# A change to a kernel

A Trainium2 kernel in Tile. Each change is traced through the code before it is run; then its result is given, and at the end why.

## The inputs

From the reference program:

~~~python
D_MODEL = 1024
BATCH = 1
SEQ = 512
DEPTH = 1
DEC_BATCH = 1
DEC_SEQ = 64
PAST_LEN = 128
CHUNK = 64
Q_BLOCK = 128
ROPE_THETA = 10000.0
NORM_EPS = 1e-6
NEG_INF = -1e30
MIX_WIDTH = D_MODEL
DIFF_HEADS = 4
DIFF_HEAD_DIM = 64
DIFF_WIDTH = DIFF_HEADS * 2 * DIFF_HEAD_DIM
MLA_HEADS = 4
MLA_Q_LORA = 256
MLA_KV_LORA = 128
MLA_NOPE = 128
MLA_ROPE = 64
MLA_V = 128
MLA_WIDTH = MLA_HEADS * MLA_V
MLA_SCALE = (MLA_NOPE + MLA_ROPE) ** -0.5
OFF_DQ = 0
OFF_DK = OFF_DQ + DIFF_WIDTH
OFF_DV = OFF_DK + DIFF_WIDTH
OFF_CQ = OFF_DV + DIFF_WIDTH
OFF_CKV = OFF_CQ + MLA_Q_LORA
OFF_KR = OFF_CKV + MLA_KV_LORA
IN_COLS = OFF_KR + MLA_ROPE
D_FF = 2816
CONV_W = 3
kernel_name = "hymba_diff_mla_convffn_stream_step"
_drawn_inputs = setup_inputs
def setup_inputs(seed: int = 0) -> dict:
    key = jax.random.key(seed)
    ks = jax.random.split(key, 32)
    f32 = jnp.float32
    def nrm(k, shape, scale=1.0):
        return jax.random.normal(k, shape, f32) * scale
    def gain(k, shape):
        return 1.0 + 0.05 * jax.random.normal(k, shape, f32)
    return {
        "x_prompt": nrm(ks[0], (BATCH, SEQ, D_MODEL)),
        "x_sample": nrm(ks[1], (DEC_BATCH, DEC_SEQ, D_MODEL)),
        "cache_diff_k": nrm(ks[2], (DEPTH, DEC_BATCH, PAST_LEN, DIFF_HEADS, 2, DIFF_HEAD_DIM)),
        "cache_diff_v": nrm(ks[3], (DEPTH, DEC_BATCH, PAST_LEN, DIFF_HEADS, 2 * DIFF_HEAD_DIM)),
        "cache_mla_ckv": nrm(ks[4], (DEPTH, DEC_BATCH, PAST_LEN, MLA_KV_LORA)),
        "cache_mla_krope": nrm(ks[5], (DEPTH, DEC_BATCH, PAST_LEN, MLA_ROPE)),
        "state_conv": nrm(ks[6], (DEPTH, DEC_BATCH, CONV_W - 1, D_FF)),
        "g_attn": gain(ks[7], (DEPTH, D_MODEL)),
        "w_in": nrm(ks[8], (DEPTH, D_MODEL, IN_COLS), D_MODEL ** -0.5),
        "lambda_q1": nrm(ks[9], (DEPTH, DIFF_HEAD_DIM), 0.1),
        "lambda_k1": nrm(ks[10], (DEPTH, DIFF_HEAD_DIM), 0.1),
        "lambda_q2": nrm(ks[11], (DEPTH, DIFF_HEAD_DIM), 0.1),
        "lambda_k2": nrm(ks[12], (DEPTH, DIFF_HEAD_DIM), 0.1),
        "g_diff_sub": gain(ks[13], (DEPTH, 2 * DIFF_HEAD_DIM)),
        "g_q_lora": gain(ks[14], (DEPTH, MLA_Q_LORA)),
        "w_q_b": nrm(ks[15], (DEPTH, MLA_Q_LORA, MLA_HEADS * (MLA_NOPE + MLA_ROPE)), MLA_Q_LORA ** -0.5),
        "g_kv_lora": gain(ks[16], (DEPTH, MLA_KV_LORA)),
        "w_kv_b": nrm(ks[17], (DEPTH, MLA_KV_LORA, MLA_HEADS * (MLA_NOPE + MLA_V)), MLA_KV_LORA ** -0.5),
        "w_out": nrm(ks[18], (DEPTH, MIX_WIDTH, D_MODEL), MIX_WIDTH ** -0.5),
        "g_ffn": gain(ks[19], (DEPTH, D_MODEL)),
        "w_up": nrm(ks[20], (DEPTH, D_MODEL, 2 * D_FF), D_MODEL ** -0.5),
        "w_conv": nrm(ks[21], (DEPTH, CONV_W, D_FF), CONV_W ** -0.5),
        "b_conv": nrm(ks[22], (DEPTH, D_FF), 0.01),
        "w_down": nrm(ks[23], (DEPTH, D_FF, D_MODEL), D_FF ** -0.5),
        "g_final": gain(ks[24], (D_MODEL,)),
    }
def setup_inputs(seed=0):
    import zlib
    import numpy as np
    out = dict(_drawn_inputs(seed))
    spreads = {}
    factors = {'lambda_q1': 18.539,
     'lambda_k1': 36.357,
     'g_q_lora': 8.0,
     'b_conv': 8.0,
     'lambda_q2': 8.0,
     'lambda_k2': 8.0}
    for name, (base, spread) in spreads.items():
        noise = np.random.default_rng([zlib.crc32(name.encode()), seed]).standard_normal(out[name].shape)
        drawn = base * np.exp(spread * noise) if base else spread * noise
        out[name] = __import__('jax').numpy.asarray(drawn.astype(out[name].dtype))
    for name, factor in factors.items():
        out[name] = (out[name] * factor).astype(out[name].dtype)
    return out
~~~

## The kernel

This version passes the check below. Parts that the changes do not touch are left out, as marked.

~~~python
import math
from contextlib import ExitStack
import numpy as np
import concourse.bacc as bacc
import concourse.bass as bass
import concourse.tile as tile
from concourse import mybir
from concourse._compat import with_exitstack
from concourse.bass_utils import run_bass_kernel_spmd
F32 = mybir.dt.float32
F32R = mybir.dt.float32r
AF = mybir.ActivationFunctionType
ALU = mybir.AluOpType
AX = mybir.AxisListType
P = 128
D = 1024
KD = D // P
SEQ = 512
DEC = 64
PAST = 128
T = SEQ + DEC
TK = SEQ + PAST + DEC
HEADS = 4
DFF = 2816
NJ = DFF // P
EPS = 1e-6
NEG = -1e30
LAM0 = 0.8 - 0.6 * math.exp(0.0)
MSCALE = 192.0 ** -0.5
DSCALE = 64.0 ** -0.5
GRP = ((0, 256), (256, 320))
SEGS = (4, 4, 4, 3, 3, 4)
GAPS = ((1.0, 1.0, 1.0), (1.2, 1.2, 1.2), (0.8, 1.2, 1.2), (0.9, 0.9, 0.9), (0.8, 1.1, 1.1), (0.9, 1.0, 0.9))
NORM_STEPS = (3, 1, 4, 2)
ROPE_STEPS, KEY_STEPS, ROW_STEPS, FIRST_WEIGHTS = 2, 4, 3, 3
SPLIT_EVERY = {"V1": 3, "U1": 2, "KR": 2, "CKV": 3, "QU": 3, "U0": 2}
# ... lines 37 to 50 stand in the diff
V_N = 160
@with_exitstack
def stream_step(ctx: ExitStack, tc: tile.TileContext, i, o):
    nc = tc.nc
    sb = ctx.enter_context(tc.tile_pool(name="sb", bufs=1))
    attention = ExitStack()
    att = attention.enter_context(tc.tile_pool(name="att", bufs=1))
    ps = ctx.enter_context(tc.tile_pool(name="ps", bufs=1, space=bass.MemoryType.PSUM))
    def psum(tag, name):
        return ps.tile([P, 512], F32, tag=tag, bufs=PS_BUFS[tag], name=name)
    def tmp(name, shape=(P, 580), tag="t", bufs=4, dt=F32):
        pool = att if tag in ATTENTION_TAGS else sb
        return pool.tile(list(shape), dt, tag=tag, bufs=bufs, name=name)
    def small(name, n, tag="sm"):
        return sb.tile([P, n], F32, tag=tag, bufs=16 if tag == "sm" else 8, name=name)
    def tt(out, a, b, op, eng=None):
        (eng or nc.vector).tensor_tensor(out=out, in0=a, in1=b, op=op)
    def stt(out, a, s, b, op0, op1):
        nc.vector.scalar_tensor_tensor(out=out, in0=a, scalar=s, in1=b, op0=op0, op1=op1)
# ... lines 70 to 81 stand in the diff
            if parts == 1 and raw is None:
                self.load()
        def load(self, part=0):
            c = self.cols[part]
            nc.sync.dma_start(out=self.raw[:, c], in_=self.src[:, c])
        def split_hi(self, part):
            c = self.cols[part]
            nc.scalar.copy(out=self.hi[:, c], in_=self.raw[:, c])
        def split_lo(self, part, eng=None):
            c = self.cols[part]
            tt(self.lo[:, c], self.raw[:, c], self.hi[:, c].bitcast(F32), ALU.subtract, eng)
        def split(self, part=0, eng=None):
            self.split_hi(part)
            self.split_lo(part, eng)
            return self
    def mm3(out, w, wcols, x, xcols, k, first, last):
        wh, wl = w.hi[:, wcols], w.lo[:, wcols]
        xh, xl = x[0][k][:, xcols], x[1][k][:, xcols]
        nc.tensor.matmul(out, lhsT=wh, rhs=xh, start=first, stop=False)
        nc.tensor.matmul(out, lhsT=wh, rhs=xl, start=False, stop=False)
        nc.tensor.matmul(out, lhsT=wl, rhs=xh, start=False, stop=last)
    def gemm(out, w, woff, x, ks, xcols, m=P):
        for n, k in enumerate(ks):
            mm3(out, w, slice(woff + n * m, woff + (n + 1) * m), x, xcols, k,
                n == 0, n == len(ks) - 1)
    def quarters(name, dt=F32R):
        tiles = [att.tile([P, 4, T], dt, tag="X", bufs=4, name=f"{name}{n}") for n in range(2)]
        return [tiles[k // 4][:, k % 4] for k in range(KD)], tiles
    vec = sb.tile([P, V_N], F32, tag="vec", name="vec")
    ident = sb.tile([P, P], F32, tag="ident", name="ident")
    ones = sb.tile([P, P], F32, tag="ones", name="ones")
    mhalf = sb.tile([P, 1], F32, tag="mhalf", name="mhalf")
    nc.vector.memset(ones, 1.0)
    nc.vector.memset(mhalf, -0.5)
    def rsqrt_small(out, ms):
        tt(out, ms, mhalf[:ms.shape[0]].broadcast_to(list(ms.shape)), ALU.pow, nc.gpsimd)
    def sum_cols(sqs, cn, tag):
        pc = psum(tag, "ncol")
# ... lines 120 to 125 left out
    def rsqrt_cols(pc, cn, n, out=None):
# ... lines 127 to 129 left out
        if full < nt:
            nc.gpsimd.memset(ms[:, full:nt], 1.0)
            nc.vector.tensor_scalar(out=ms[:cn - full * P, full:nt], in0=pc[:cn - full * P, full:nt],
                                    scalar1=1.0 / n, scalar2=EPS, op0=ALU.mult, op1=ALU.add)
        nc.vector.tensor_scalar(out=ms[:, :full], in0=pc[:, :full], scalar1=1.0 / n, scalar2=EPS,
                                op0=ALU.mult, op1=ALU.add)
        rc = out if out is not None else small("rc", nt, "sn")
        rsqrt_small(rc[:, :nt], ms)
        return rc
    def spread(rc, c0, cn, tag="acc"):
        pb = psum(tag, "rbc")
        for n in range(0, cn, P):
            w, t = min(P, cn - n), (c0 + n) // P
            nc.tensor.transpose(out=pb[:, n:n + w], in_=rc[:w, t:t + 1].broadcast_to([w, P]),
                                identity=ident[:w, :w])
        return pb
# ... lines 146 to 150 left out
    spin = psum("T", "spin")
# ... lines 152 to 155 left out
    xall = sb.tile([P, KD + KD * T], F32, tag="X3", name="xraw")
    g_attn = xall[:, :KD]
    xraw = xall[:, KD:].rearrange("p (k t) -> p k t", k=KD)
    pieces = [slice(0, 256), slice(256, 512), slice(512, 1024)]
    w_k = [Weights(i["w_in"][n], 1024, f"wk{n}", pieces) for n in range(2)]
    w_q = [Weights(i["w_in"][2 + n], 1024, f"wq{n}", 2) for n in range(2)]
    def load_x(c0, c1):
        nc.sync.dma_start(out=xall[:, c0:c1], in_=i["xT"][:, c0:c1])
    def load_tile(k):
        load_x(KD + k * T, KD + (k + 1) * T)
    load_x(0, KD + GRP[1][0])
    w_k[0].load(0)
    w_k[1].load(0)
    load_x(KD + GRP[1][0], KD + T)
# ... lines 170 to 182 left out
    nc.sync.dma_start(out=vec, in_=i["vec"])
# ... lines 184 to 186 left out
    for name in ("cos", "sin"):
        raw = tmp(name, (P, T), tag="cs", bufs=2)
        nc.sync.dma_start(out=raw, in_=i[name])
        cs.append(raw)
    lraw = tmp("lraw", (P, 256), tag="ob", bufs=3)
    nc.sync.dma_start(out=lraw, in_=i["lam"])
    sqt = sb.tile([P, KD, T], F32, tag="M", bufs=2, name="sqt")
    kacc = {(g, n): psum(tag, f"kacc{n}")
            for (g, n), tag in zip(((0, 0), (0, 1), (1, 0), (1, 1)), ("acc", "acc", "acc", "S"))}
    def x_hi(k, c):
        nc.scalar.activation(out=xh[k][:, c], in_=xraw[:, k, c], func=AF.Copy, scale=g_attn[:, k:k + 1])
    def x_lo(k, c):
        stt(xl[k][:, c], xraw[:, k, c], g_attn[:, k:k + 1], xh[k][:, c].bitcast(F32), ALU.mult, ALU.subtract)
    def square(k):
        if k in ACT_SQUARES:
            nc.scalar.activation(out=sqt[:, k, :], in_=xraw[:, k, :], func=AF.Square)
        else:
            tt(sqt[:, k, :], xraw[:, k, :], xraw[:, k, :], ALU.mult, nc.gpsimd)
            if k != POOL_SQUARES[0]:
                square_add(POOL_SQUARES[0], k, nc.gpsimd)
    def square_add(k, m, eng=None):
        tt(sqt[:, k, :], sqt[:, k, :], sqt[:, m, :], ALU.add, eng)
    def k_step(k, g):
        c0, cn = GRP[g]
        wc = slice(k * P, (k + 1) * P)
        xc = slice(c0, c0 + cn)
        outs = [kacc[g, n][:, :cn] for n in range(2)]
        for n in range(2):
            nc.tensor.matmul(outs[n], lhsT=w_k[n].hi[:, wc], rhs=xh[k][:, xc], start=(k == 0), stop=False)
        for n in range(2):
            nc.tensor.matmul(outs[n], lhsT=w_k[n].hi[:, wc], rhs=xl[k][:, xc], start=False, stop=False)
        for n in range(2):
            nc.tensor.matmul(outs[n], lhsT=w_k[n].lo[:, wc], rhs=xh[k][:, xc], start=False,
                             stop=(k == KD - 1))
    A, B = (slice(c0, c0 + cn) for c0, cn in GRP)
    full = slice(0, T)
# ... lines 223 to 234 left out
    for k in range(1, KD):
# ... lines 236 to 250 left out
    for k in ACT_SQUARES[1:]:
        if k + 2 >= KD:
            square_add(0, k)
    square_add(0, POOL_SQUARES[0])
    for part in range(2):
        w_q[1].split(part)
    r_col = sb.tile([P, 5], F32, tag="rcol", name="r_col")
    r_bc = att.tile([P, T], F32, tag="r", name="r_bc")
    tabs = [tmp(name + "r", tag="rtab", bufs=2) for name in ("cos", "sin")]
    def norm_steps():
        rsqrt_cols(sum_cols([sqt[:, 0, :]], T, "T"), T, D, r_col)
        yield ROW_STEPS
        for c0, cn in GRP:
            pb = spread(r_col, c0, cn, "T")
            nc.scalar.copy(out=r_bc[:, c0:c0 + cn], in_=pb[:, :cn])
            yield 1
        for c0, cn in GRP:
            for n in range(2):
                tt(tabs[n][:, c0:c0 + cn], cs[n][:, c0:c0 + cn], r_bc[:, c0:c0 + cn], ALU.mult)
    nlam = sb.tile([P, 1], F32, tag="nlam", name="nlam")
    gsub = sb.tile([P, 1], F32, tag="gsub", name="gsub")
    def lam_gain():
        lv = lraw.rearrange("p (a b d) -> p a b d", a=2, b=2)
        lprod = tmp("lprod", (P, 2, 64), tag="rd", bufs=2)
        tt(lprod, lv[:, :, 0, :], lv[:, :, 1, :], ALU.mult)
        lsum = small("lsum", 2)
        nc.vector.tensor_reduce(out=lsum, in_=lprod, axis=AX.X, op=ALU.add)
        lexp = small("lexp", 2)
        nc.scalar.activation(out=lexp, in_=lsum, func=AF.Exp)
        tt(nlam, lexp[:, 1:2], lexp[:, 0:1], ALU.subtract)
        nc.vector.tensor_scalar(out=nlam, in0=nlam, scalar1=-LAM0, scalar2=None, op0=ALU.add)
        nc.vector.tensor_scalar(out=gsub, in0=vec[:, V_GS:V_GS + 1], scalar1=1.0 - LAM0, scalar2=None,
                                op0=ALU.mult)
    qkT = sb.tile([P, HEADS, T + TK], F32, tag="X3", name="qkT")
# ... lines 285 to 289 left out
    def rope_evac(pa, c0, cn, ctab, stab, scale):
        out = []
        for tab in (ctab, stab):
            pr = tmp("pr", (P, 320), tag="rp", bufs=4)
            if scale is None:
                tt(pr[:, :cn], pa[:, :cn], tab[:, c0:c0 + cn], ALU.mult)
            else:
                stt(pr[:, :cn], pa[:, :cn], scale, tab[:, c0:c0 + cn], ALU.mult, ALU.mult)
            out.append(pr)
        return out
    def steps(out, w, woff, x, ks, xcols, m=P):
        ks = list(ks)
        cost = 6 * (xcols.stop - xcols.start) / 2400
        for n, k in enumerate(ks):
            mm3(out, w, slice(woff + n * m, woff + (n + 1) * m), x, xcols, k,
# ... lines 305 to 307 left out
    def rotate(cos_sin, st, c0, cn, eng):
        (ac, as_), (bc, bs) = cos_sin
        tt(st[0][:, c0:c0 + cn], ac[:, :cn], bs[:, :cn], ALU.subtract, eng)
        tt(st[1][:, c0:c0 + cn], bc[:, :cn], as_[:, :cn], ALU.add, eng)
    def store_pair(st, pair, is_k):
        for n in range(2):
            for hm in range(4):
                h, m = 2 * pair + hm // 2, hm % 2
                rows = slice(64 * m + 32 * n, 64 * m + 32 * n + 32)
                dst = kT[rows, h, 0:T] if is_k else qT[rows, h, :]
                nc.sync.dma_start(out=dst, in_=st[n][32 * hm:32 * hm + 32, :T])
            if is_k:
                nc.sync.dma_start(out=o["kd"][2 * pair + n], in_=st[n][:, :T])
    def rope_scale(is_k):
        return None if is_k else DSCALE
    def held_pair(accs, is_k):
        st = [tmp(f"st{n}") for n in range(2)]
# ... lines 325 to 329 left out
    def qk_pair(ws, is_k):
        st = [tmp(f"st{n}") for n in range(2)]
# ... lines 332 to 348 left out
    def values(wv, half):
        hc = slice(half * 256, half * 256 + 256)
        for t in range(5):
            acc = psum("acc", "pv")[:, :256]
            for k in range(KD):
                wh = wv[k // 4].hi[:, (k % 4) * 256:(k % 4) * 256 + 256]
                wl = wv[k // 4].lo[:, (k % 4) * 256:(k % 4) * 256 + 256]
# ... lines 356 to 365 left out
            else:
                dst = vd[:DEC, 5, hc]
# ... lines 368 to 373 left out
    mixd = sb.tile([P, 2, HEADS, T], F32R, tag="M", bufs=2, name="mixd")
# ... lines 375 to 380 left out
        p = att.tile([P, 512], F32, tag="P", bufs=4, name="p")
# ... lines 382 to 396 left out
    class Block:
# ... lines 398 to 400 left out
        def finish(self):
            return None
    class DiffBlock(Block):
        def __init__(self, h, b, head):
            self.h, self.b, self.head, self.nk = h, b, head, P * (b + 1)
# ... lines 406 to 417 left out
        def combine(self):
            p0, p1 = self.p
# ... lines 420 to 431 left out
        def finish(self):
            if self.b == 3:
                h = self.h
                return diff_norm(self.head["O"], 4, self.head["sums"],
                                 [(mixd[:, 0, h, 0:SEQ], mixd[:, 1, h, 0:SEQ], slice(0, SEQ))])
    class DiffSample(DiffBlock):
        masked = False
        def __init__(self, pair):
            self.pair, self.b, self.head, self.nk = pair, 0, {}, PAST + DEC
# ... lines 441 to 454 left out
        def finish(self):
            hs = [2 * self.pair + e for e in range(2)]
            return diff_norm(self.head["O"], 1, self.head["sums"][:, 0:1],
                             [(mixd[:, 0, h, SEQ:T], mixd[:, 1, h, SEQ:T], slice(64 * e, 64 * e + 64))
                              for e, h in enumerate(hs)])
    def diff_norm(O, n, sums, store):
# ... lines 461 to 470 left out
        rn = small("orn", n)
# ... lines 472 to 480 left out
        for hi, lo, cols in store:
# ... lines 482 to 484 left out
    lat = sb.tile([P, 2 * (2 * T + TK)], F32R, tag="M", bufs=2, name="lat")
# ... lines 486 to 489 left out
    class Latent:
        def __init__(self, n, gcol):
            self.n, self.gcol = n, gcol
            self.raws = []
# ... lines 494 to 525 left out
        nc.scalar.copy(out=hi, in_=src)
# ... lines 527 to 609 left out
        for c0, cn, dst in ((0, SEQ, knp), (SEQ, PAST + DEC, kns)):
# ... lines 611 to 625 left out
    class LatentBlock(Block):
        def __init__(self, h, b, head):
            self.h, self.b, self.head, self.nk = h, b, head, P * (b + 1)
            self.c0 = P * (b % 2)
# ... lines 630 to 635 left out
        def begin(self):
            S = psum("S", "Sm")
# ... lines 638 to 658 left out
        def finish(self):
            if self.b % 2:
                return latent_out(self.head["O"], self.h, *GRP[self.b // 2])
    def latent_out(O, h, c0, cn):
        if "mixm" not in lw:
            lw["mixm"] = sb.tile([P, 2, HEADS, T], F32R, tag="M", bufs=2, name="mixm")
        hi, lo = (lw["mixm"][:, n, h, c0:c0 + cn] for n in range(2))
        ob = tmp("omb", (P, 320), tag="ob", bufs=3)
        nc.scalar.copy(out=ob[:, :cn], in_=O[:, :cn])
        yield
        nc.scalar.copy(out=hi, in_=ob[:, :cn])
        yield
        tt(lo, ob[:, :cn], hi.bitcast(F32), ALU.subtract)
    class LatentSample(LatentBlock):
        masked = False
        def __init__(self, h):
            self.h, self.nk = h, PAST + DEC
# ... lines 676 to 686 left out
        def finish(self):
            return None
# ... lines 689 to 693 left out
    def out_steps(w, half, x, ks, grp, f, tag):
        c0, cn = TG[grp]
        acc = psum(tag, "yacc")
        yield from steps(acc[:, :cn], w, half, x, ks, slice(c0, c0 + cn))
        dst = lw["x1"][:, f, c0:c0 + cn]
# ... lines 699 to 702 left out
    class Norm:
        def __init__(self, grp, name, relaxed):
            self.relaxed = relaxed
            self.c0, self.cn = TG[grp]
            self.acc = tmp(name, (P, 320), tag="rtab", bufs=2)
            self.n = 0
            self.last = []
        def add(self, f):
            src = x1[:, f, self.c0:self.c0 + self.cn]
# ... lines 712 to 714 left out
            else:
                sq = tmp("nsq", (P, 320), tag="rd", bufs=2)
                nc.scalar.activation(out=sq[:, :self.cn], in_=src, func=AF.Square)
                if self.n == 7 and not self.relaxed:
                    self.last.append(sq)
                else:
                    tt(acc, acc, sq[:, :self.cn], ALU.add, nc.gpsimd)
            self.n += 1
        def regions(self):
            full, rest = self.cn // P, self.cn % P
            out = [(slice(0, P), slice(0, full))]
            return out + [(slice(0, rest), slice(full, full + 1))] if rest else out
        def columns(self, sqs, tag):
            pc = psum(tag, "ncol")
# ... lines 729 to 734 left out
        def finish(self):
            self.ms = small("ms", 3, "sn")
            nt = (self.cn + P - 1) // P
            part = self.ms if self.relaxed else small("part", 3, "sn")
            if len(self.regions()) > 1:
                nc.gpsimd.memset(self.ms[:, nt - 1:nt], 1.0)
            pc = self.columns([self.acc], "O")
            for r, t in self.regions():
                nc.vector.tensor_scalar(out=part[r, t], in0=pc[r, t], scalar1=1.0 / D,
                                        scalar2=EPS, op0=ALU.mult, op1=ALU.add)
            if not self.relaxed:
                pc = self.columns(self.last, "T")
                for r, t in self.regions():
                    stt(self.ms[r, t], pc[r, t], 1.0 / D, part[r, t], ALU.mult, ALU.add)
            self.rc = small("rc", 3, "sn")
            rsqrt_small(self.rc[:, :nt], self.ms[:, :nt])
        def spread(self):
            return spread(self.rc, 0, self.cn, "O")
    MD = tuple([mixd[:, n, k] for k in range(HEADS)] for n in range(2))
    def w_out_diff(ws, fp):
        for e in range(2):
            for grp in range(2):
                yield from out_steps(ws[0], e * 512, MD, range(4), grp, 2 * fp + e, "acc")
    def w_in(idx, n=2):
        return [(i["w_in"][idx + m], 1024, f"wi{idx + m}") for m in range(n)]
    def w_v(half):
        return [(i["w_v"][half, n], 1024, f"wv{half}{n}") for n in range(2)]
    fill = [
        ("V0", w_v(0), lambda ws: values(ws, 0)),
        ("K1", w_in(4), lambda ws: qk_pair(ws, True)),
        ("Q1", w_in(6), lambda ws: qk_pair(ws, False)),
        ("V1", w_v(1), lambda ws: values(ws, 1)),
# ... lines 767 to 770 left out
        ("U0", [(i["w_kvb"], 1024, "wkv")], lambda ws: (lw.update(wkv=ws[0]), head_up(0))[1]),
        ("U1", [], lambda ws: head_up(1)),
        ("VM", [], lambda ws: v_up(lw["wkv"])),
        ("U2", [], lambda ws: head_up(2)),
        ("U3", [], lambda ws: head_up(3)),
    ] + [(f"W{fp}", [(i["w_out"][0, fp], 1024, f"wo{fp}")], lambda ws, fp=fp: w_out_diff(ws, fp))
         for fp in range(4)]
    class Filler:
        def __init__(self):
            self.credit = 0.0
            self.count = 0
            self.name = "start"
            self.done = set()
            self.gates = {"VM", "W0"}
            self.sides = []
            self.gen = None
            self.specs = [w for item in fill for w in item[1]]
            self.loaded, self.todo = [], []
            for _ in range(3):
                self.load()
        def load(self):
            if len(self.loaded) < len(self.specs):
                src, n, name = self.specs[len(self.loaded)]
                w = Weights(src, n, name, n // 512)
                self.loaded.append(w)
# ... lines 796 to 798 left out
        def split(self):
            w, part, half = self.todo.pop(0)
            if half == w.split_lo and self.name in POOL_SPLITS:
                half(part, nc.gpsimd)
            else:
                half(part)
            if part == len(w.cols) - 1 and half == w.split_lo:
                w.ready = True
                self.load()
        def beside(self, name, gen):
            self.sides.append([1, gen, name])
        def advance(self, side):
            side[0] = next(side[1], None)
            if side[0] is None:
                self.sides.remove(side)
        def finish(self, *names):
            for side in list(self.sides):
                while side[2] in names and side in self.sides:
                    self.advance(side)
        def step(self):
# ... lines 819 to 822 left out
            if self.gen is None:
                at = next((n for n, item in enumerate(fill)
                           if item[0] not in self.done and item[0] not in self.gates), None)
                if at is None:
                    return None
                self.name, specs, run = fill[at]
                first = sum(len(item[1]) for item in fill[:at])
                ws = self.loaded[first:first + len(specs)]
                while not all(w.ready for w in ws):
                    self.split()
                self.finish(*{"QU": ["q"], "U0": ["kv"]}.get(self.name, []))
# ... lines 834 to 836 left out
                self.ahead = self.loaded[first + len(specs):first + len(specs) + after]
                self.gen = run(ws)
            self.count += 1
            if self.todo and self.todo[0][0] in self.ahead and self.count % SPLIT_EVERY.get(self.name, 1) == 0:
                self.split()
            cost = next(self.gen, None)
            if cost is None:
                self.done.add(self.name)
# ... lines 845 to 847 left out
        def run(self, us):
            self.credit = min(self.credit + us, us + 1.0)
            while self.credit > 0:
                cost = self.step()
                if cost is None:
                    break
                self.credit -= cost
        def need(self, *names):
            for name in names:
                while name not in self.done:
                    if self.step() is None:
                        raise RuntimeError(name)
    blocks = []
    for pair in range(2):
# ... lines 862 to 864 left out
        blocks.append(DiffSample(pair))
    ND = len(blocks)
    for grp in range(2):
        sample = None
        for h in range(HEADS):
            if grp == 1 and h % 2 == 0:
                sample = LatentSample(h)
                blocks.append(sample)
# ... lines 873 to 875 left out
    QT = ("S", "O", "O", "acc")
    qacc = {}
    def q_products():
        for g, (c0, cn) in enumerate(GRP):
            for n in range(2):
                qacc[g, n] = psum(QT[2 * g + n], f"qacc{n}")
                yield from steps(qacc[g, n][:, :cn], w_q[n], 0, X, range(KD), slice(c0, c0 + cn))
# ... lines 883 to 887 left out
    def first_weights():
        yield FIRST_WEIGHTS
        for _ in range(8):
            filler.split()
            yield 1
    chains = [[0, first_chain()], [0, first_weights()]]
    def go():
        for ch in list(chains):
            ch[0] -= 1
            if ch[0] <= 0:
                ch[0] = next(ch[1], None)
                if ch[0] is None:
                    chains.remove(ch)
# ... lines 901 to 904 left out
    while chains:
# ... lines 906 to 909 left out
    if True:
# ... lines 911 to 916 left out
        at = {}
# ... lines 918 to 923 left out
        for slot in range(max(k[0] for k in at) + 2):
# ... lines 925 to 927 left out
            if slot == ND:
                filler.finish("key", "rope0", "rope1")
# ... lines 930 to 939 left out
            if c is blocks[ND]:
# ... lines 941 to 944 left out
            if c and c.finish is not None:
                t = c.finish()
                if t is not None:
                    next(t)
                    tails.append(t)
            if c is blocks[ND - 1]:
                filler.gates.discard("VM")
            if slot == ND + 2:
                filler.gates.discard("W0")
            filler.run(gap[2])
        filler.need("W3")
    order.close()
    attention.close()
    ffn = ctx.enter_context(tc.tile_pool(name="ffn", bufs=1, reuse_waits="tile"))
# ... lines 959 to 970 stand in the diff
        split(BLOCKS[name][0][:, n], BLOCKS[name][1][:, n], src)
    def first_half(rn, k0, k1):
        for k in range(k0, k1):
# ... lines 974 to 996 stand in the diff
    for grp in range(2):
        for f in range(KD):
            out_gemm(wo[f // 2], (f % 2) * 512, MM, range(4), grp, f, ("acc", "S")[grp])
            nrm[grp].add(f)
            if grp == 1:
                if f == N2_FINISH:
                    nrm[0].finish()
                if f == N2_SPREAD:
                    rn = nrm[0].spread()
                first_half(rn, *behind(f, N2_SPREAD)) if f >= N2_SPREAD else None
# ... lines 1007 to 1025 stand in the diff
                at = base + off + n * P
                wh, wl = w.hi[:, at:at + P], w.lo[:, at:at + P]
                xh, xl = x[0][:, k], x[1][:, k]
                nc.tensor.matmul(acc, lhsT=wh, rhs=xh, start=first and n == 0, stop=False, skip_group_check=True)
                nc.tensor.matmul(acc, lhsT=wh, rhs=xl, start=False, stop=False, skip_group_check=True)
                nc.tensor.matmul(acc, lhsT=wl, rhs=xh, start=False, stop=(n == len(ks) - 1), skip_group_check=True)
# ... lines 1032 to 1046 stand in the diff
                self.banks[bank] = psum(tag, f"u{bank}")[:, :HALF]
            acc = self.banks[bank]
            self.w.product(acc, name, BLOCKS[x], range(4), 0, first)
            return acc
        def p1(self):
            nc.scalar.copy(out=self.U, in_=self.product("a", "acc", "A11", "B11"))
# ... lines 1053 to 1093 stand in the diff
            ch.p1()
            if self.prev:
                self.prev.p4()
            ch.p2()
            self.rest(ch)
        def rest(self, ch):
            ch.p6()
            if self.prev:
                self.prev.p3()
            ch.p7()
            ch.p5()
            self.prev = ch
        def flush(self):
            self.prev.p4()
# ... lines 1108 to 1114 stand in the diff
        if not last:
            for fp in range(4):
                w = down_w(s, fp)
                for e in range(2):
                    for grp in range(2):
                        out_gemm(w, e * n * P, A, range(n), grp, 2 * fp + e, DOWN_TAGS[(2 * (2 * fp + e) + grp) % len(DOWN_TAGS)])
            return
        ws = [down_w(s, fp) for fp in range(4)]
        def product(acc, grp, f, ks):
            c0, cn = TG[grp]
            for k in ks:
                at = (f % 2 * n + k) * P
                mm3(acc[:, :cn], ws[f // 2], slice(at, at + P), A, slice(c0, c0 + cn), k, k == 0, k == n - 1)
        def project(grp, f, nrm, acc=None, ks=range(n)):
            c0, cn = TG[grp]
            if acc is None:
                acc = psum(("acc", "S")[grp], "yacc")
            product(acc, grp, f, ks)
            y = x1[:, f, c0:c0 + cn]
            tt(y, y, acc[:, :cn], ALU.add)
            nrm.add(f)
            nc.scalar.activation(out=y, in_=y, func=AF.Copy, scale=vec[:, V_GO + f:V_GO + f + 1])
        def store(grp, rn, f, e):
            c0, cn = TG[grp]
            y = x1[:, f:e, c0:c0 + cn]
            tt(y, y, rn[:, :cn].unsqueeze(1).broadcast_to([P, e - f, cn]), ALU.mult)
            nc.sync.dma_start(out=o["y"][:, f:e, c0:c0 + cn], in_=y)
        last = Norm(1, "nf1", True)
        early = [psum("S", "yacc") for _ in range(2)]
        for f in range(2):
            product(early[f], 1, f, range(n - 1))
        for f in range(2):
            project(1, f, last, early[f], range(n - 1, n))
        for f in range(2, KD):
            project(1, f, last)
        nrm = Norm(0, "nf0", False)
        for f in range(8):
            project(0, f, nrm)
            if f == Y_FINISH:
                last.finish()
            if f == Y_SPREAD:
                rn = last.spread()
            if f >= Y_SPREAD:
                store(1, rn, *behind(f, Y_SPREAD))
        nrm.finish()
        rn = nrm.spread()
        for f, e in zip(Y_CUTS[:-1], Y_CUTS[1:]):
            store(0, rn, f, e)
    chains = Chains()
    acts = []
    j = 0
    for s, n in enumerate(SEGS):
        act = sb.tile([P, 2, n, T], F32R, tag="M", bufs=2, name=f"act{s}")
        acts.append(act)
        def done(j, c, act=act, base=j):
# ... lines 1170 to 1187 stand in the diff
        chains.flush()
        if s > 0:
            down(s - 1, acts[s - 1], False)
    nc.sync.dma_start(out=o["conv"], in_=cst)
    down(len(SEGS) - 1, acts[-1], True)
def _tables():
    inv = (np.float32(10000.0) ** (-np.arange(32, dtype=np.float32) * np.float32(2.0 / 64))).astype(np.float32)
    pos = np.concatenate([np.arange(SEQ), PAST + np.arange(DEC)]).astype(np.float32)
    ang = (pos[:, None] * inv[None, :]).astype(np.float32).astype(np.float64)
    cos = np.tile(np.cos(ang).T, (4, 1))
    sin = np.tile(np.sin(ang).T, (4, 1))
    f = lambda a: np.ascontiguousarray(a.astype(np.float32))
    return f(cos), f(sin)
def _ktiles(w):
    k, n = w.shape
    return np.ascontiguousarray(w.reshape(k // P, P, n).transpose(1, 0, 2)).reshape(P, -1)
def _layout(a):
# ... lines 1205 to 1207 left out
    d["xT"] = np.ascontiguousarray(np.concatenate(
        [a["g_attn"][0].reshape(KD, P).T, x.T.reshape(KD, P, T).transpose(1, 0, 2).reshape(P, KD * T)], 1))
    w_in = a["w_in"][0]
    tiles = []
    for pair in range(2):
        for off in (512, 0):
            for half in range(2):
                cols = np.concatenate([off + (4 * pair + hm) * 64 + 32 * half + np.arange(32)
                                       for hm in range(4)])
                tiles.append(w_in[:, cols])
# ... lines 1218 to 1233 left out
    wu = a["w_up"][0].reshape(KD, P, 2 * NJ, P)
    d["w_up"] = np.ascontiguousarray(wu.transpose(2, 1, 0, 3)).reshape(2 * NJ, P, 1024)
    wd = a["w_down"][0].reshape(NJ, P, 4, 2, P)
    j = 0
    for s, n in enumerate(SEGS):
        d[f"w_dn{s}"] = np.ascontiguousarray(wd[j:j + n].transpose(2, 1, 3, 0, 4)).reshape(4, P, 2 * n * P)
# ... lines 1240 to 1246 left out
    d["vec"] = np.ascontiguousarray(np.concatenate([
        fm(a["g_attn"][0]), fm(a["g_ffn"][0]), fm(a["g_final"]), fm(a["g_q_lora"][0]),
        fm(a["g_kv_lora"][0]), fm(a["g_diff_sub"][0]),
        a["w_conv"][0].reshape(3, NJ, P).transpose(2, 1, 0).reshape(P, -1),
        fm(a["b_conv"][0]),
        a["state_conv"][0, 0].reshape(2, NJ, P).transpose(2, 1, 0).reshape(P, -1)], 1))
# ... lines 1253 to 1257 left out
_OUTS = {"kd": (4, P, T), "vp": (P, 4, 512), "vs": (DEC, 512), "ckv": (P, T), "kr": (DEC, T),
         "conv": (P, NJ, 4), "y": (P, KD, T)}
def kernel(**inputs):
# ... lines 1261 to 1271 left out
    vp = g["vp"].transpose(1, 0, 2).reshape(SEQ, 4, 128)
# ... lines 1273 to 1275 left out
    conv = g["conv"].transpose(2, 1, 0).reshape(4, DFF)
    c = np.ascontiguousarray
    return (c(y[None, :SEQ]), c(y[None, SEQ:]),
            c(kd[None, None, :SEQ]), c(vp[None, None]), c(ckv[None, None, :SEQ]), c(kr[None, None, :SEQ]),
            c(conv[None, None, :2]),
            c(kd[None, None, SEQ:]), c(vs[None, None]), c(ckv[None, None, SEQ:]), c(kr[None, None, SEQ:]),
            c(conv[None, None, 2:]))
~~~

## The check

Each version is built for the chip and then run in the instruction-level simulator with its race detector on. The run must end, and the outputs must be finite and agree with the reference within bounds. A version can fail by a data race, a semaphore race, a deadlock, NaN or inf, wrong values, a read of memory that it has not written, or a refusal by the build. The simulator fills memory that was never written with NaN and refuses most reads of bytes that still belong to an earlier tile. Tile gives a tile its slot at its first write; tiles of one tag take their slots in the order in which the code first writes them, while other ready work may be reordered; a deadlock over slots is found when the kernel is built.

## Change 1, to the kernel above

~~~diff
--- before.py
+++ after.py
@@ -37,14 +37,13 @@
 POOL_SPLITS = ("CQ", "CKV", "KR", "QU")
 ACT_SQUARES, POOL_SQUARES = (0, 2, 4, 6, 7), (1, 3, 5)
 N2_FINISH, N2_SPREAD = 2, 4
-S4_POOL = True
 Y_FINISH, Y_SPREAD, Y_CUTS = 1, 3, (0, 1, 3, 5, 8)
 DOWN_TAGS = ("T", "O", "acc", "S")
 PS_BUFS = {"acc": 3, "S": 2, "T": 1, "O": 2}
 ATTENTION_TAGS = ("cs", "rp", "ob")
 HALF = T // 2
 TG = ((0, HALF), (HALF, HALF))
-SLOTS = NJ - 2
+ST_BUFS = 2
 V_GF, V_GO = 8, 16
 V_GQ, V_GKV, V_GS = 24, 26, 27
 V_CW, V_CB, V_ST = 28, 94, 116
@@ -70,12 +69,21 @@
     def split(hi, lo, src, eng=None):
         nc.scalar.copy(out=hi, in_=src)
         tt(lo, src, hi.bitcast(F32), ALU.subtract, eng)
+    raws = {"n": 0, "more": None}
+    def raw_tile(name):
+        raws["n"] += raws["more"] is not None
+        if raws["n"] % 4 == 3:
+            return raws["more"].tile([P, 1024], F32, tag="wraw", bufs=1, name=name)
+        return sb.tile([P, 1024], F32, tag="wraw", bufs=3, name=name)
     class Weights:
-        def __init__(self, src, n, name, parts=1, raw=None):
-            self.raw = sb.tile([P, 1024], F32, tag="wraw", bufs=3, name=name + "r") if raw is None else raw
+        def __init__(self, src, n, name, parts=1, raw=None, own=None):
+            self.raw = raw_tile(name + "r") if raw is None else raw
             self.ready = False
-            self.hi = sb.tile([P, 1024], F32R, tag="whi", bufs=4, name=name + "h")
-            self.lo = sb.tile([P, 1024], F32R, tag="wlo", bufs=4, name=name + "l")
+            if own is None:
+                self.hi = sb.tile([P, 1024], F32R, tag="whi", bufs=4, name=name + "h")
+                self.lo = sb.tile([P, 1024], F32R, tag="wlo", bufs=4, name=name + "l")
+            else:
+                self.hi, self.lo = own
             self.cols = parts if isinstance(parts, list) else [
                 slice(n * m // parts, n * (m + 1) // parts) for m in range(parts)]
             self.src = src
@@ -959,12 +967,14 @@
     x1, mixm = lw["x1"], lw["mixm"]
     MM = tuple([mixm[:, n, k] for k in range(HEADS)] for n in range(2))
     wo = [Weights(i["w_out"][1, fp], 1024, f"wp{fp}").split() for fp in range(4)]
+    raws["more"] = ffn
     BLOCKS = {}
-    for name in ("B11", "B21", "T2", "T3", "T1", "T4", "B22"):
+    for name in ("B11", "B21", "X4", "B22", "X6", "X7", "X5"):
         BLOCKS[name] = [ffn.tile([P, 4, HALF], F32R, tag=f"{name}{m}", name=f"{name}{m}") for m in range(2)]
     h2f = sb.tile([P, KD, T], F32, tag="M", bufs=2, name="h2f")
-    h2t = ffn.tile([P, 2, 4, HALF], F32, tag="act", name="h2t")
+    h2t = sb.tile([P, 2, 4, HALF], F32, tag="M", bufs=2, name="h2t")
     t1, t2 = slice(0, HALF), slice(HALF, T)
+    every = slice(0, 4)
     def normed(k, c, rn):
         stt(h2f[:, k, c], x1[:, k, c], vec[:, V_GF + k:V_GF + k + 1], rn[:, :HALF], ALU.mult, ALU.mult)
     def block(name, n, src):
@@ -974,23 +984,20 @@
             normed(k, t1, rn)
             block(("B11", "B21")[k // 4], k % 4, h2f[:, k, t1])
     def second_half(rn):
-        for n in range(4):
-            b11, b12 = h2f[:, n, t1], h2f[:, n, t2]
-            b21, b22 = h2f[:, n + 4, t1], h2f[:, n + 4, t2]
-            T1, T2 = h2t[:, 0, n], h2t[:, 1, n]
-            normed(n, t2, rn)
-            normed(n + 4, t2, rn)
-            tt(T1, b12, b11, ALU.subtract, nc.gpsimd)
-            tt(T2, b22, T1, ALU.subtract)
-            block("T2", n, T2)
-        for n in range(4):
-            b12, b22 = h2f[:, n, t2], h2f[:, n + 4, t2]
-            tt(b12, b22, b12, ALU.subtract, nc.gpsimd)
-        block("T3", slice(0, 4), h2f[:, 0:4, t2])
-        block("T1", slice(0, 4), h2t[:, 0])
-        tt(h2f[:, 4:8, t1], h2f[:, 4:8, t1], h2t[:, 1], ALU.subtract)
-        block("T4", slice(0, 4), h2f[:, 4:8, t1])
-        block("B22", slice(0, 4), h2f[:, 4:8, t2])
+        for k in range(KD):
+            normed(k, t2, rn)
+            block(("X4", "B22")[k // 4], k % 4, h2f[:, k, t2])
+    def mixed_blocks():
+        b11, b12, b21, b22 = h2f[:, 0:4, t1], h2f[:, 0:4, t2], h2f[:, 4:8, t1], h2f[:, 4:8, t2]
+        x5, x6 = h2t[:, 0], h2t[:, 1]
+        tt(x5, b11, b12, ALU.subtract)
+        tt(b12, b12, b22, ALU.subtract)
+        tt(x6, b12, b11, ALU.subtract)
+        block("X6", every, x6)
+        block("X7", every, b12)
+        block("X5", every, x5)
+        tt(b21, b21, x6, ALU.add)
+        block("X4", every, b21)
     def behind(f, m):
         return (max(f - m, 0) * KD // (KD - m), max(f + 1 - m, 0) * KD // (KD - m))
     nrm = [Norm(grp, f"n2{grp}", grp == 0) for grp in range(2)]
@@ -1007,19 +1014,19 @@
     class SevenWeights:
         def __init__(self, upper, lower, name):
             wu, wl = Weights(upper, 1024, name + "u"), Weights(lower, 1024, name + "l")
-            st = ffn.tile([P, 1024], F32, tag="st", name=name + "s")
+            st = ffn.tile([P, 1024], F32, tag="st", bufs=ST_BUFS, name=name + "s")
             L, R = slice(0, 512), slice(512, 1024)
             u, l = wu.raw, wl.raw
-            tt(st[:, L], l[:, L], l[:, R], ALU.add, nc.gpsimd)
             wu.split()
-            tt(st[:, R], st[:, L], u[:, L], ALU.subtract, nc.gpsimd)
-            tt(l[:, L], u[:, L], l[:, L], ALU.subtract, nc.gpsimd)
+            tt(st[:, R], u[:, L], l[:, L], ALU.add)
+            tt(l[:, L], l[:, L], l[:, R], ALU.add)
+            tt(st[:, L], u[:, L], l[:, L], ALU.add)
             ws = Weights(None, 1024, name + "s", raw=st).split()
             wl.split()
-            tt(u[:, R], u[:, R], st[:, R], ALU.subtract, nc.gpsimd)
-            w4 = Weights(None, 512, name + "x", raw=u[:, R]).split(0, nc.gpsimd if S4_POOL else None)
-            self.of = {"A11": (wu, 0), "A12": (wu, 512), "S3": (wl, 0), "A22": (wl, 512),
-                       "S1": (ws, 0), "S2": (ws, 512), "S4": (w4, 0)}
+            tt(u[:, R], u[:, R], st[:, L], ALU.add)
+            w4 = Weights(None, 512, name + "x", raw=u[:, R]).split()
+            self.of = {"A11": (wu, 0), "A12": (wu, 512), "F2": (ws, 0), "F3": (ws, 512), "F1": (wl, 0),
+                       "A22": (wl, 512), "F4": (w4, 0)}
         def product(self, acc, name, x, ks, off, first):
             w, base = self.of[name]
             for n, k in enumerate(ks):
@@ -1032,15 +1039,61 @@
     cst = sb.tile([P, NJ, 4], F32, tag="cst", name="cst")
     zero = sb.tile([P, 2], F32, tag="zero", name="zero")
     nc.vector.memset(zero, 0.0)
-    class UpChain:
+    class Gated:
         def __init__(self, j, done):
             self.j, self.done = j, done
-            self.w = SevenWeights(i["w_up"][j], i["w_up"][NJ + j], f"w{j}")
+            self.weights()
             self.G = tmp("G", tag="rtab", bufs=2)
             self.U = ffn.tile([P, HALF], F32, tag="u", bufs=2, name="u")
             nc.gpsimd.tensor_copy(out=self.G[:, 0:2], in_=zero)
             nc.gpsimd.tensor_copy(out=self.G[:, 514:516], in_=vec[:, V_ST + 2 * j:V_ST + 2 * j + 2])
             self.banks = {}
+        def late(self):
+            m = SEQ - HALF
+            return ((self.G[:, 2 + HALF:514], slice(0, m)), (self.G[:, 516:580], slice(m, HALF)))
+        def early(self):
+            return self.G[:, 2:2 + HALF]
+        def conv(self):
+            j, G = self.j, self.G
+            nc.gpsimd.tensor_copy(out=cst[:, j, 0:2], in_=G[:, 512:514])
+            nc.gpsimd.tensor_copy(out=cst[:, j, 2:4], in_=G[:, 578:580])
+            cw = [vec[:, V_CW + 3 * j + n:V_CW + 3 * j + n + 1] for n in range(3)]
+            cb = vec[:, V_CB + j:V_CB + j + 1]
+            c = self.c = tmp("conv", tag="t", bufs=4)
+            nc.scalar.activation(out=c[:, :578], in_=G[:, 0:578], func=AF.Identity, scale=cw[0], bias=cb)
+            stt(c[:, :578], G[:, 1:579], cw[1], c[:, :578], ALU.mult, ALU.add)
+            stt(c[:, :578], G[:, 2:580], cw[2], c[:, :578], ALU.mult, ALU.add)
+            a = self.a = tmp("silu", tag="t", bufs=4)
+            nc.scalar.activation(out=a[:, :578], in_=c[:, :578], func=AF.Silu)
+        def finish(self, u):
+            c, a = self.c, self.a
+            tt(c[:, t1], a[:, t1], self.U, ALU.mult)
+            tt(c[:, HALF:512], a[:, HALF:512], u[:, :SEQ - HALF], ALU.mult)
+            tt(c[:, 512:576], a[:, 514:578], u[:, SEQ - HALF:HALF], ALU.mult)
+            self.done(self.j, c)
+    class PlainUp(Gated):
+        def weights(self):
+            self.w = [Weights(i["w_up"][n * NJ + self.j], 1024, f"w{self.j}{n}").split() for n in range(2)]
+        def half(self, n, w):
+            acc = psum("S", "uplain")[:, :HALF]
+            names = (("B11", "B21"), ("X4", "B22"))[n]
+            x = tuple([BLOCKS[names[k // 4]][m][:, k % 4] for k in range(KD)] for m in range(2))
+            gemm(acc, self.w[w], 0, x, range(KD), slice(0, HALF))
+            return acc
+        def gate(self, n):
+            g = self.half(n, 1)
+            for dst, c in self.late() if n else ((self.early(), t1),):
+                nc.scalar.copy(out=dst, in_=g[:, c])
+        def up(self, n):
+            u = self.half(n, 0)
+            if n == 0:
+                nc.scalar.copy(out=self.U, in_=u)
+            else:
+                self.finish(u)
+    class UpChain(Gated):
+        def weights(self):
+            j = self.j
+            self.w = SevenWeights(i["w_up"][j], i["w_up"][NJ + j], f"w{j}")
         def product(self, bank, tag, name, x):
             first = bank not in self.banks
             if first:
@@ -1053,41 +1106,22 @@
         def p2(self):
             tt(self.U, self.U, self.product("c", "O", "A12", "B21"), ALU.add)
         def p6(self):
-            nc.scalar.copy(out=self.G[:, 2:2 + HALF], in_=self.product("a", "acc", "S2", "T2"))
-        def late(self):
-            m = SEQ - HALF
-            return ((self.G[:, 2 + HALF:514], slice(0, m)), (self.G[:, 516:580], slice(m, HALF)))
+            a = self.product("a", "acc", "F2", "X6")
+            nc.scalar.activation(out=self.early(), in_=a, func=AF.Copy, scale=-1.0)
         def p7(self):
-            b = self.product("b", "S", "S3", "T3")
+            b = self.product("b", "S", "F3", "X7")
             for dst, c in self.late():
                 nc.scalar.copy(out=dst, in_=b[:, c])
         def p5(self):
-            a = self.product("a", "acc", "S1", "T1")
+            a = self.product("a", "acc", "F1", "X5")
             for dst, c in self.late():
-                tt(dst, dst, a[:, c], ALU.add)
+                tt(dst, dst, a[:, c], ALU.subtract)
         def p4(self):
-            dst = self.G[:, 2:2 + HALF]
-            tt(dst, dst, self.product("b", "S", "A22", "T4"), ALU.add)
+            dst = self.early()
+            tt(dst, dst, self.product("b", "S", "A22", "X4"), ALU.add)
             self.conv()
-        def conv(self):
-            j, G = self.j, self.G
-            nc.gpsimd.tensor_copy(out=cst[:, j, 0:2], in_=G[:, 512:514])
-            nc.gpsimd.tensor_copy(out=cst[:, j, 2:4], in_=G[:, 578:580])
-            cw = [vec[:, V_CW + 3 * j + n:V_CW + 3 * j + n + 1] for n in range(3)]
-            cb = vec[:, V_CB + j:V_CB + j + 1]
-            c = self.c = tmp("conv", tag="t", bufs=4)
-            nc.scalar.activation(out=c[:, :578], in_=G[:, 0:578], func=AF.Identity, scale=cw[0], bias=cb)
-            stt(c[:, :578], G[:, 1:579], cw[1], c[:, :578], ALU.mult, ALU.add)
-            stt(c[:, :578], G[:, 2:580], cw[2], c[:, :578], ALU.mult, ALU.add)
-            a = self.a = tmp("silu", tag="t", bufs=4)
-            nc.scalar.activation(out=a[:, :578], in_=c[:, :578], func=AF.Silu)
         def p3(self):
-            u = self.product("a", "acc", "S4", "B22")
-            c, a = self.c, self.a
-            tt(c[:, t1], a[:, t1], self.U, ALU.mult)
-            tt(c[:, HALF:512], a[:, HALF:512], u[:, :SEQ - HALF], ALU.mult)
-            tt(c[:, 512:576], a[:, 514:578], u[:, SEQ - HALF:HALF], ALU.mult)
-            self.done(self.j, c)
+            self.finish(self.product("a", "acc", "F4", "B22"))
     class Chains:
         prev = None
         def add(self, ch):
@@ -1108,7 +1142,10 @@
             self.prev.p3()
             self.prev = None
     def down_w(s, fp):
-        return Weights(i[f"w_dn{s}"][fp], 2 * SEGS[s] * P, f"wd{s}{fp}").split()
+        own = None
+        if s < len(SEGS) - 1:
+            own = [ffn.tile([P, 1024], F32R, tag=f"wd{m}", name=f"wd{m}") for m in range(2)]
+        return Weights(i[f"w_dn{s}"][fp], 2 * SEGS[s] * P, f"wd{s}{fp}", own=own).split()
     def down(s, act, last):
         n = SEGS[s]
         A = tuple([act[:, m, k] for k in range(n)] for m in range(2))
@@ -1170,18 +1207,24 @@
             split(act[:, 0, j - base, :], act[:, 1, j - base, :], c[:, :T])
         for slot in range(n):
             if j == 0:
-                first = [UpChain(m, done) for m in range(2)]
-                first[0].p1()
+                plain = PlainUp(0, done)
+                plain.gate(0)
                 nrm[1].finish()
-                first[0].p2()
-                rn = nrm[1].spread()
-                second_half(rn)
-                first[1].p1()
-                first[1].p2()
-                chains.rest(first[0])
-                chains.flush()
-            elif j == 1:
-                chains.rest(first[1])
+                plain.up(0)
+                second_half(nrm[1].spread())
+                ahead = []
+                for m in (1, 2):
+                    ahead.append(UpChain(m, done))
+                    ahead[-1].p1()
+                    ahead[-1].p2()
+                plain.gate(1)
+                plain.conv()
+                plain.up(1)
+                mixed_blocks()
+            elif j <= 2:
+                chains.rest(ahead[j - 1])
+                if j == 1:
+                    chains.flush()
             else:
                 chains.add(UpChain(j, done))
             j += 1
~~~

### Trace

1. The hunks, in order.
   - Constants: `S4_POOL` and `SLOTS` go; `ST_BUFS = 2` comes.
   - `raw_tile`: every fourth raw after `raws["more"] = ffn` comes from `ffn` tag `wraw`, one buffer. `Weights` gains `own`.
   - Blocks renamed to X4, X5, X6, X7. `h2t` moves from `ffn` tag `act` to `sb` tag `M`, `bufs=2`.
   - `second_half` now writes only `h2f`, X4 and B22. `mixed_blocks` makes the combinations.
   - `SevenWeights`: new sums F1 to F4, moved from gpsimd to vector; `st` has two buffers.
   - `Gated`, `PlainUp`, `UpChain`: chain 0 is computed plainly, chains 1 and up by seven products.
   - `down_w`: own hi/lo tiles in `ffn` tags `wd0`, `wd1` except for the last segment.
   - Schedule for `j == 0`, 1 and 2: plain 0, then chains 1 and 2 ahead.

2. Is the new algebra right? Write u = [A11|A12], l = [A21|A22]. The weight lines give F3 = A11+A21, F1 = A21+A22, F2 = A11+A21+A22 and F4 = A12+F2; `st[:, R]` reads `l[:, L]` before `l[:, L]` changes. The inputs are X5 = B11−B12, X7 = B12−B22, X6 = X7−B11, X4 = B21+X6.
   - Early gate: −(A11·B11 + F2·X6) + F3·X7 + A22·X4 reduces to A21·B11 + A22·B21.
   - Late gate: F3·X7 − (A11·B11 + F2·X6 + F1·X5) reduces to A21·B12 + A22·B22.
   - Up, late: A11·B11 + F2·X6 + F1·X5 + F4·B22 reduces to A11·B12 + A12·B22.

   `scale=-1.0` in `p6` and `ALU.subtract` in `p5` carry the signs, so the values are sound.

3. Are the names written before they are read? `PlainUp.half(1, ...)` reads X4 as B12, and `second_half` stores the t2 half of k 0..3 under X4 first. Later `block("X4", every, b21)` overwrites it after `plain.gate(1)` and `plain.up(1)` in the code, an ordering that Tile's tracked accesses keep. X6, X7 and X5 are written in `mixed_blocks` before `chains.rest(ahead[0])` reads them.

4. New operands. `p6` is a scalar activation from PSUM to SBUF; `p5`, `p4` and `finish` each take one PSUM tensor on vector, within the limit of one PSUM tensor input that the Trainium skill's "PSUM — Partial Sum Buffer" states. The gpsimd copies touch `G`, `zero`, `vec` and `cst`, all SBUF. Nothing illegal shows.

5. PSUM slots for the first trips. `S` (2): gate(0), up(0), gate(1), up(1), each evacuated by a following copy or multiply. `O` (2): the norm column, the spread, then bank c of chain 1 and of chain 2; the spread is released once `second_half` has run. `acc` (3): bank a of chains 1 and 2. Enough banks.

6. `whi`/`wlo`, four slots each. First writes: plain 0, plain 1, chain 1 wu, ws, wl, w4, chain 2 wu, and so on. Does chain 1's wl starve? Its wu is last read in `p2` (A12), so wl takes that slot. w4 needs plain 1's slot, freed by gate(1), and chain 2's wu needs plain 0's, freed by up(1). Both come after chain 2's `p1` in code, but their matmuls need only blocks made by `second_half` and banks of tag `S`. They are ready work that may be moved ahead, so this queue can move by itself.

7. Tag `M`, two slots in `sb`. Its users around here are `mixm`, `h2f`, `h2t` and `act0` (`act = sb.tile([P, 2, n, T], F32R, tag="M", bufs=2, ...)`). `mixm` is released after the output projections. Slots are given at first write, so the order of first writes decides:
   - `h2f`: `normed`, in `first_half`.
   - `h2t`: nothing in the new `second_half` writes it. Its first write is `tt(x5, b11, b12, ALU.subtract)` with `x5 = h2t[:, 0]`, in `mixed_blocks()`.
   - `act0`: `plain.up(1)` calls `self.finish(u)`, which calls `self.done(self.j, c)`, whose body is `split(act[:, 0, j - base, :], act[:, 1, j - base, :], c[:, :T])`.

   In the schedule `plain.up(1)` stands on the line before `mixed_blocks()`. So the order is `h2f`, `act0`, `h2t`.

8. Who can free a slot for `h2t`? Slots are held by `h2f` and `act0`.
   - `h2f` is still to be read by `mixed_blocks` itself: `tt(x5, b11, b12, ...)`, `tt(x6, b12, b11, ...)`, `block("X7", every, b12)`, `tt(b21, b21, x6, ...)`. Two of those write `h2t` and one reads it, so `h2f` cannot be released until `h2t` has a slot.
   - `act0` is read by `down(0, acts[0], False)`, traced after segment 1's chains, and it must first be filled for j = 1, 2, 3 (`SEGS[0]` is 4). Those fills come from `done` of chains 1 to 3, which need `p6` (X6), `p7` (X7) and `p5` (X5). X5 and X6 are copied out of `h2t`, and X4 needs `x6`.

   So `h2t` waits on `h2f` or `act0`, and both wait on `h2t`.

9. Can reordering break the cycle? The write to x5 depends only on `h2f`, so it would be ready early. But tiles of one tag are first written in code order, which puts `act0` ahead of it. Could `act0` be delayed until `h2t` is released? That would need the reverse order. The old code had no such problem: `h2t` lived in `ffn` under tag `act`, leaving `M` for `h2f` and `act0`. The tile() call for `h2t` does precede that of `act0`, but that call gives no slot.

10. Could an earlier tile still free a third slot? No; both requests say `bufs=2`, and `mixm` only makes room for `act0`. The cycle closes on every schedule.

11. Remaining places, briefly. `raw_tile` count: plain raws are n = 1, 2, chain 1's upper raw is n = 3 and comes from `ffn`, its lower raw is n = 4 from `sb`; four raws in total. `wd0`/`wd1` have one slot each, reused after each pair of output tiles, with no circular need. Space per partition: `h2t` leaves `ffn` (−9216 bytes), against +4096 raw, +4096 `st` and +8192 `wd`, about 7 KiB of growth; the total cannot be formed, since tile lines are left out.

12. Weighing. Algebra, names, PSUM banks and the weight slots hold. The one fault is the slot cycle on `M`: `h2f` and `act0` occupy both slots while `h2t` is needed to release either. It is certain and would be met when the build schedules the kernel, before any simulation. A space refusal is the only rival and rests on unseen totals. The forecast is a deadlock found by the build.

Verdict before the run: it deadlocks (chance of passing: 5 in 100).

### Result

The version deadlocked.

~~~text
DeadlockException: Deadlock detected!
Tile w4ur_3927 (needed by I-3930, InstDMACopy from kernel.py::94) is waiting for a slot of tag 'wraw' of pool 'sb' (bufs=3); all of that tag's slots are held by w2lr_3499, w2ur_3495, w3lr_3755.
Tile w5ur_4026 (needed by I-4029, InstDMACopy from kernel.py::94) is waiting for a slot of tag 'wraw' of pool 'ffn' (bufs=1); all of that tag's slots are held by w3ur_3751.
Tile G_3776 (needed by I-3778, InstTensorCopy from kernel.py::1048) is waiting for a slot of tag 'rtab' of pool 'sb' (bufs=2); all of that tag's slots are held by G_3463, G_3520.
Tile w2lh_3500 (needed by I-3513, InstTensorCopy from kernel.py::97) is waiting for a slot of tag 'whi' of pool 'sb' (bufs=4); all of that tag's slots are held by w1lh_3443, w1sh_3452, w1xh_3459, w2sh_3509.
Tile h2t_3013 (needed by I-3617, InstTensorTensor from kernel.py::66) is waiting for a slot of tag 'M' of pool 'sb' (bufs=2); all of that tag's slots are held by act0_3324, h2f_3012.
If the tiles on a line above must be live at the same time, raise bufs= for their tag or give some of them another tag.
  line 1309, in kernel: with tile.TileContext(nc) as tc:
~~~

## Trying a fix

Steps 7 to 9 found this: the message's `h2t_3013` waits on tag `M` behind `act0_3324` and `h2f_3012`. The `wraw`, `rtab` and `whi` lines stall behind it. Moving `mixed_blocks()` whole would make `plain.up(1)` read an overwritten X4, so only that copy stays behind.

~~~diff
--- before.py
+++ after.py
@@ -998,5 +998,4 @@
         block("X5", every, x5)
         tt(b21, b21, x6, ALU.add)
-        block("X4", every, b21)
     def behind(f, m):
         return (max(f - m, 0) * KD // (KD - m), max(f + 1 - m, 0) * KD // (KD - m))
@@ -1220,6 +1219,7 @@
                 plain.gate(1)
                 plain.conv()
+                mixed_blocks()
                 plain.up(1)
-                mixed_blocks()
+                block("X4", every, h2f[:, 4:8, t1])
             elif j <= 2:
                 chains.rest(ahead[j - 1])
~~~

First writes on `M` become `h2f`, `h2t`, `act0`. Every use of `h2t` now precedes `plain.up(1)` and needs no chain, so its slot can pass to `act0`; `h2f` follows after the X4 copy and frees one for `act1`. X4 still holds B12 for `plain.up(1)`. No bytes are added. The remaining risk is a space refusal or a later fault that the deadlock hid, since many tile lines are left out. Chance of passing: 80 in 100.

The patched version passed the check.

The run confirms that putting the uses of `h2t` ahead of `plain.up(1)` removes the deadlock, and that no space refusal or other fault remains for the check; the patched version was not run on a chip. The patch cures the fault. It gives up one freedom: the first write of `act0` now waits until `h2t` or `h2f` has been released. The two hunks were run only together.

## Why change 1 failed

The rule that decides the case is the check's stated one: tiles of one tag are first written in code order. When a tile waits for a slot of its tag, at least one tile that holds a slot must therefore be releasable without the waiting tile and without any tile that comes later in that order. In the patched version `h2f` still cannot be released before `h2t` is written, but `mixm` can be, and its slot serves `h2t`.

On a chip. The build stops while the instructions are being ordered, so no program exists and nothing reaches a chip.

The trace in hindsight. The forecast was right. Steps 7 to 9 decided it. Step 6 goes too far where it says "this queue can move by itself": it stopped counting at chain 2's wu. Next come w2s and w2l, and w2l needs a slot from w1s, w1l, w1x or w2s, all read by products on X6, X7, X5, X4 or B22 in `rest` and `flush`; the message shows these four holding `whi`. That wait follows from the `M` cycle and went with it. Step 11's raw count agrees with `w3ur` and `w5ur` in `ffn`, and its growth is 16384 − 9216 = 7168 bytes. Its space doubt is settled: the patched version keeps those additions and builds.

To carry over. When a tile moves to a shared tag or the order of first writes on a tag changes, list the first writes of that tag in code order. Wherever a tile must wait for a slot, check that at least one tile holding a slot can be released without the waiting tile and without any later tile of the tag.
